# A change to a kernel

A Trainium2 kernel in Tile. Each change is traced through the code before it is run; then its result is given, and at the end why.

## The inputs

From the reference program:

~~~python
D_MODEL = 1024
BATCH = 1
SEQ = 512
DEPTH = 1
N_HEADS_A = 8
HEAD_DIM = 64
N_KV_GROUPS = 2
Q_PER_GROUP = N_HEADS_A // N_KV_GROUPS
D_ATTN = N_HEADS_A * HEAD_DIM
D_KV = N_KV_GROUPS * HEAD_DIM
CMP_BLOCK = 32
CMP_STRIDE = 16
CMP_HIDDEN = 256
SLC_BLOCK = 64
N_SELECT = 16
N_LOCAL = 2
WINDOW = 512
Q_CHUNK = 128
ATTN_SCALE = HEAD_DIM ** -0.5
NEG = -1e30
FORCE_SCORE = 1e4
D_RNN = D_MODEL
N_RNN_BLOCKS = 16
RNN_BLOCK = D_RNN // N_RNN_BLOCKS
CONV_WIDTH = 4
LRU_C = 8.0
D_FF = 4 * D_MODEL
EPS = 1e-6
IN_SIZES = (D_ATTN, D_KV, D_KV, D_KV, D_KV, D_KV, D_KV, N_HEADS_A * 3, D_RNN, D_RNN, D_MODEL, D_MODEL)
IN_SPLITS = tuple(int(v) for v in np.cumsum(IN_SIZES)[:-1])
D_IN = int(sum(IN_SIZES))
kernel_name = "hybrid_nsa_rglru_gated_block"
~~~

The reference program's inputs, by name, type and shape:

~~~text
x: float32 [1, 512, 1024]
norm1_w: float32 [1, 1024]
w_in: float32 [1, 1024, 5400]
cmp_pos_k: float32 [1, 32, 64]
cmp_pos_v: float32 [1, 32, 64]
cmp_k_w1: float32 [1, 2048, 256]
cmp_k_w2: float32 [1, 256, 64]
cmp_v_w1: float32 [1, 2048, 256]
cmp_v_w2: float32 [1, 256, 64]
conv_w: float32 [1, 4, 1024]
conv_b: float32 [1, 1024]
lru_w_a: float32 [1, 16, 64, 64]
lru_b_a: float32 [1, 1024]
lru_w_i: float32 [1, 16, 64, 64]
lru_b_i: float32 [1, 1024]
lru_lambda: float32 [1, 1024]
w_up_attn: float32 [1, 512, 1024]
w_up_rnn: float32 [1, 1024, 1024]
w_out: float32 [1, 1024, 1024]
norm2_w: float32 [1, 1024]
mlp_w1: float32 [1, 1024, 4096]
mlp_w2: float32 [1, 4096, 1024]
final_norm_w: float32 [1024]
~~~

## The kernel

This version passes the check below.

~~~python
from contextlib import ExitStack
import concourse.bass as bass
import concourse.tile as tile
from concourse import mybir
from concourse._compat import with_exitstack
F32 = mybir.dt.float32
F32R = mybir.dt.float32r
BF16 = mybir.dt.bfloat16
NW = 10
AF = mybir.ActivationFunctionType
OP = mybir.AluOpType
AX = mybir.AxisListType
P = 128
S = 512
D = 1024
KD = D // P
NH = 8
NG = 2
DH = 64
NT = S // P
NCB = 32
EPS = 1e-6
ASC = DH ** -0.5
NEG = -1e30
FT = 32
CDF = 1
NTMP = 13
NWARM = 10
DMA_AHEAD = 5
CONV_AHEAD = 2
AV_LAG = 2
PORD = (1, 5, 6, 2, 7, 4, 3)
PLAST = (1, 5, 6, 2, 7, 4, 3)
SDVE = (15, 103)
PW = (1, 5, 6, 2, 7, 4, 3)
UORD = (0, 4, 1, 5, 2, 6, 3, 7)
WLO = "dd" * 14
HSEQ = "0PP1PP2PP3P"
TD = 2
QL = 6
YPOOL = (0,)
ML = 6
KLP = "dp"
QLP = "dd"
HLO = "dd"
ELO = "dd" * 7
LLO = "dd" * 14
PARTS = 2
MID = "kvSTcccccccc"
HPT = "mm"
HQD = 4
KPD = 3
XLO = "pd"
XHI = "ad"
XA, XB = 4, 20
XSTEP = 2
XN = 3
SCT = "av"
CDEL = 0
CLO = "ppdd" * 4
GSTEP = (2,) * 16
VEC = {}
_o = 0
for _n, _w in (("n1", 8), ("n2", 8), ("cw", 32), ("cb", 8), ("ba", 8), ("bi", 8), ("lam", 8)):
    VEC[_n] = (_o, _o + _w)
    _o += _w
NVEC = _o
RORDER = [(0, 0)] + [x for c in range(1, 8) for x in ((0, c), (1, c - 1))] + [(1, 7)]
@with_exitstack
def kernel_body(ctx: ExitStack, tc: tile.TileContext, a, out: bass.AP):
    nc = tc.nc
    pe, act, dve, pool, sp = nc.tensor, nc.scalar, nc.vector, nc.gpsimd, nc.sync
    const = ctx.enter_context(tc.tile_pool(name="const", bufs=1))
    ring = ctx.enter_context(tc.tile_pool(name="ring", bufs=1))
    wpool = ctx.enter_context(tc.tile_pool(name="wpool", bufs=3))
    tmp = ctx.enter_context(tc.tile_pool(name="tmp", bufs=NTMP))
    small = ctx.enter_context(tc.tile_pool(name="small", bufs=4))
    psum = ctx.enter_context(tc.tile_pool(name="psum", bufs=2, space=bass.MemoryType.PSUM))
    ctx.enter_context(tc.manual_schedule(engines={nc.tensor.engine, nc.sync.engine}))
    def f(x):
        return x.bitcast(F32)
    RING = {"X": 16, "A": 8, "B": 8, "R": 16, "T": 8}
    def rt(tag, name, dt=F32):
        return ring.tile([P, S], dt, name=name, tag=tag, bufs=RING[tag])
    def tt(name, shape=None, dt=F32):
        return tmp.tile(shape or [P, S], dt, name=name, tag="tmp")
    def wt(name, dt=F32R):
        return wpool.tile([P, 1024], dt, name=name, tag="w", bufs=NW)
    def pt(tag, name, shape=None):
        return psum.tile(shape or [P, S], F32, name=name, tag=tag)
    def st(name, shape):
        return small.tile(shape, F32, name=name)
    warm = const.tile([P, S], BF16, name="warm")
    dve.memset(warm, 0.0)
    tiny = const.tile([P, 1], F32, name="tiny")
    dve.memset(tiny, 0.0)
    act.activation(tiny, tiny, AF.Exp)
    wps = pt("av", "warm_ps")
    for _ in range(NWARM):
        pe.matmul(wps, lhsT=warm[:, 0:P], rhs=warm, start=True, stop=True)
    vec = const.tile([P, NVEC], F32, name="vec")
    sp.dma_start(vec, a["vec"])
    def v(n, c, k=1):
        o = VEC[n][0] + c * k
        return vec[:, o:o + k]
    jobs = []
    def job(src, n=1024, lo="dd", hi="aa"):
        jobs.append((src, n, lo + hi))
    for t in range(4):
        job(None)
    job(a["wz"][0])
    job(a["wz"][1])
    VK = ((0, 3), (3, 6), (6, 8))
    for k0, k1 in VK:
        job(a["wv"][:, k0 * 280:k1 * 280], (k1 - k0) * 280)
    job(a["wz"][2])
    job(a["wz"][3])
    mid = {"g": [a["wz"][t] for t in range(20, 36)], "c": [a["cw1"][c] for c in range(8)]}
    for x in MID:
        if x in mid:
            job(mid[x].pop(0), lo=CLO[2 * (7 - len(mid["c"])):][:2] if x == "c" else "dd")
    for w in mid["g"]:
        job(w)
    tail = [a["wz"][4 + 2 * c + kind] for kind, c in RORDER] + [a["wua"][n] for n in range(4)]
    for n, w in enumerate(tail):
        if XA <= n < XB:
            job(w, lo=XLO, hi=XHI)
        else:
            job(w)
    for j in UORD:
        job(a["wur"][j])
    WHEAD = len(jobs)
    for n, p in enumerate(PW):
        for u in range(2):
            jobs.append((("w", p, u), 1024, WLO[4 * n + 2 * u:][:2] + "aa"))
    CH = [[2 * n, 2 * n + 1] for n in range(6)] + [[12, 13, 14, 15]]
    NC = len(CH)
    CH = dict(enumerate(CH), w=[100, 101, 102, 103])
    units = ["h0", "h1", "h2", "h3"]
    for n in range(NC - 1):
        prods = list(PORD)
        units += [(n, prods.pop(0), 0) if x == "P" else f"h{4 * n + 4 + int(x)}" for x in HSEQ]
    units += [f"h{b}" for b in range(FT - 4, FT)]
    units += [(NC - 1, p, u) for p in PLAST for u in range(2)]
    LHEAD = len(jobs) + len(units) - 14
    for n, x in enumerate(units):
        if isinstance(x, str):
            job(a["w1"][int(x[1:])], lo=HLO)
        elif x[0] < NC - 1:
            jobs.append((x, 1024, ELO[2 * PORD.index(x[1]):][:2] + "aa"))
        else:
            jobs.append((x, 1024, LLO[2 * (n - len(units) + 14):][:2] + "aa"))
    raws, convs = {}, {}
    nxt = {"dma": 0, "conv": 0, "use": 0}
    def dma_to(i):
        while nxt["dma"] <= min(i, len(jobs) - 1):
            n = nxt["dma"]
            src, w, _ = jobs[n]
            if isinstance(src, tuple):
                if src[0] == NC - 1 and PLAST.index(src[1]) == 2 and nxt["use"] <= LHEAD:
                    break
                if src[0] == "w" and PW.index(src[1]) == 2 and nxt["use"] <= WHEAD:
                    break
                p_dma(*src)
                nxt["dma"] += 1
                continue
            if n >= 4:
                hi = wt("whi")
                pool.dma_start(hi[:, :w], src)
                raws[n] = hi
                nxt["dma"] += 1
                continue
            r = wt("wraw", F32)
            raws[n] = r
            if n < 4:
                for h in range(2):
                    k = 2 * n + h
                    sp.dma_start(xT[k], a["xT"][k])
                    sp.dma_start(r[:, h * S:(h + 1) * S], a["wq"][k])
            nxt["dma"] += 1
    def split(hi, lo, src, eng="d", he="a"):
        if he == "a":
            act.copy(hi, src)
        else:
            dve.tensor_copy(hi, src)
        (pool if eng == "p" else dve).tensor_tensor(lo, src, f(hi), op=OP.subtract)
    def conv_to(i, parts=1):
        while nxt["conv"] <= min(i, len(jobs) - 1):
            n = nxt["conv"]
            src, w, eng = jobs[n]
            dma_to(n)
            if not isinstance(src, tuple):
                hi, lo = raws[n], wt("wlo")
                act.activation(lo[:, :w], f(hi[:, :w]), AF.Copy, scale=-1.0)
                pool.dma_start(lo[:, :w], src, accum_op=OP.add)
                convs[n] = (hi, lo)
            else:
                hi = wt("whi")
                lo = wt("wlo")
                q = -(-w // (2 * parts)) * 2
                for m in range(parts):
                    sl = slice(m * q, min(w, (m + 1) * q))
                    if isinstance(jobs[n][0], tuple):
                        fn = lambda hi=hi, lo=lo, sl=sl, n=n, eng=eng, m=m: p_conv(jobs[n][0], m, hi[:, sl], lo[:, sl], eng[m])
                    else:
                        fn = lambda hi=hi, lo=lo, sl=sl, n=n, eng=eng, m=m: split(hi[:, sl], lo[:, sl], raws[n][:, sl], eng[m % 2], eng[2 + m % 2])
                    if m == 0:
                        fn()
                    else:
                        defer(m, fn)
                convs[n] = (hi, lo)
            nxt["conv"] += 1
    RPOS = {0: [(0, 0)], 1: [(0, 1)], 2: [(1, 1)], 3: [(1, 0)]}
    RW = {0: [(0, 0)], 1: [(0, 1)], 2: [(1, 1), (1, 0)]}
    if PW[1] == 2:
        RW = {0: [(0, 0)], 1: [(1, 0)], 2: [(0, 1), (1, 1)]}
    RLAST = {0: [(0, 0)], 1: [(0, 1)], 2: [(1, 1), (1, 0)]}
    BUSE = {1: (0, 0), 5: (0, 0), 6: (0, 0), 7: (0, 1), 2: (1, 0), 4: (0, 0), 3: (1, 1)}
    PREP = {5: ((0, 0), (0, 1), (0, 0)), 6: ((0, 0), (1, 1), (0, 0)), 7: ((0, 1), (1, 1), (0, 1)),
            4: ((0, 0), (1, 0), (0, 0))}
    AFTER = {1: (5,), 5: (6, 7), 6: (4,)}
    braw = {}
    def p_dma(n, prod, u):
        last = n == NC - 1
        pos = (PW if n == "w" else PLAST if last else PORD).index(prod)
        prs = CH[n][2 * u:2 * u + 2]
        if n == "w":
            if pos == 2 and u == 0:
                for x, y in RW[2][::-1] if RW[2][0] == (1, 1) else RW[2]:
                    for pr in CH[n]:
                        braw[pr, x, y] = rt("R", f"braw{pr}_{x}{y}")
            for x, y in RW.get(pos, ()):
                if pos < 2:
                    r = wt("wraw", F32)
                for m, pr in enumerate(prs):
                    if pos < 2:
                        braw[pr, x, y] = r[:, m * S:(m + 1) * S]
                    sp.dma_start(braw[pr, x, y], a["wo"][pr - 100, x, y])
            return
        for x, y in (RLAST if last else RPOS).get(pos, ()):
            for pr in prs:
                r = rt("R" if last and x else "B", f"braw{pr}_{x}{y}")
                sp.dma_start(r, a["w2"][pr * 2 + x, y])
                braw[pr, x, y] = r
    def p_conv(key, m, hi, lo, eng):
        n, prod, u = key
        pr = CH[n][2 * u + m]
        split(hi, lo, braw[(pr,) + BUSE[prod]], eng)
        for nx in AFTER.get(prod, ()):
            o, i0, i1 = (braw[(pr,) + k] for k in PREP[nx])
            pool.tensor_tensor(o, i0, i1, op=OP.subtract)
    def wnext():
        i = nxt["use"]
        nxt["use"] += 1
        conv_to(i)
        dma_to(i + DMA_AHEAD)
        conv_to(i + CONV_AHEAD, PARTS)
        return convs.pop(i) if i in convs else raws[i]
    lanes = []
    deferred = []
    step = [3]
    slot = [0]
    def defer(n, fn):
        deferred.append((slot[0] + n, fn))
    def tick():
        slot[0] += 1
        due = [x for x in deferred if x[0] <= slot[0]]
        deferred[:] = [x for x in deferred if x[0] > slot[0]]
        for _, fn in due:
            fn()
        for ln in list(lanes):
            if next(ln, "end") == "end":
                lanes.remove(ln)
    def drain():
        while lanes or deferred:
            tick()
    xT = [rt("T", f"xT{k}") for k in range(KD)]
    dma_to(3)
    ones = const.tile([P, P], F32, name="ones")
    dve.memset(ones, 1.0)
    ident = const.tile([P, P], F32, name="ident")
    pool.affine_select(ident, ones, pattern=[[-1, P]], compare_op=OP.is_equal, fill=0.0,
                       base=0, channel_multiplier=1)
    mhalf = const.tile([P, NT], F32, name="mhalf")
    dve.memset(mhalf, -0.5)
    def ss_mm(sqs, nt, name):
        ps = pt("av", name + "_ss", [P, nt])
        n = len(sqs)
        for m, sq in enumerate(sqs):
            for i in range(nt):
                pe.matmul(ps[:, i:i + 1], lhsT=sq[:, i * P:(i + 1) * P], rhs=ones[:, 0:1],
                          start=(m == 0 and i == 0), stop=(m == n - 1), skip_group_check=True)
        return ps
    def ss_pow(ps, nt, power, name, r=None):
        ms = st(name + "_ms", [P, nt])
        dve.tensor_scalar(ms, ps, 1.0 / D, EPS, op0=OP.mult, op1=OP.add)
        if r is None:
            r = st(name + "_r", [P, nt])
        if power == -1:
            dve.reciprocal(r, ms)
        else:
            pool.tensor_tensor(r, ms, mhalf[:, :nt], op=OP.pow)
        return r
    def ss_bcast(r, nt, name):
        pb = pt("av", name + "_b", [P, nt * P])
        for i in range(nt):
            pe.matmul(pb[:, i * P:(i + 1) * P], lhsT=r[:, i:i + 1].to_broadcast([P, P]), rhs=ident,
                      start=(i == 0), stop=True, skip_group_check=True)
        return pb
    sqa = tt("sqa")
    qps = [pt("mm", "q0"), pt("mm", "q1"), pt("s", "q2"), pt("s", "q3")]
    rb = const.tile([P, S], F32, name="rb")
    xwh, xwl, wq = [], [], []
    for k in range(KD):
        if k % 2 == 0:
            raw = raws[k // 2]
            wh2 = wt("whi")
            wl2 = wt("wlo")
            nxt["use"] += 1
            nxt["conv"] += 1
        hs = slice((k % 2) * S, (k % 2 + 1) * S)
        xh = rt("R", f"xwh{k}", F32R)
        xl = rt("R", f"xwl{k}", F32R)
        act.copy(wh2[:, hs], raw[:, hs])
        act.activation(xh, xT[k], AF.Identity, scale=v("n1", k))
        dve.tensor_tensor(wl2[:, hs], raw[:, hs], f(wh2[:, hs]), op=OP.subtract)
        dve.scalar_tensor_tensor(xl, xT[k], v("n1", k), f(xh), op0=OP.mult, op1=OP.subtract)
        if k == 0:
            pool.tensor_tensor(sqa, xT[k], xT[k], op=OP.mult)
        else:
            sq = tt("sq")
            act.activation(sq, xT[k], AF.Square)
            pool.tensor_tensor(sqa, sqa, sq, op=OP.add)
        xwh.append(xh)
        xwl.append(xl)
        wq.append((wh2[:, hs], wl2[:, hs]))
    rc = const.tile([P, NT], F32, name="rc")
    rch = const.tile([P, NT], F32, name="rch")
    for k in range(KD):
        for t in range(3):
            for j in range(4):
                cs = slice(j * P, (j + 1) * P)
                l_, r_ = ((wq[k][0], xwh[k]), (wq[k][1], xwh[k]), (wq[k][0], xwl[k]))[t]
                pe.matmul(qps[j], lhsT=l_[:, cs], rhs=r_, start=(k == 0 and t == 0),
                          stop=(k == KD - 1 and t == 2))
        if k == 5:
            ss = ss_mm([sqa], NT, "n1")
            rs_ = ss_pow(ss, NT, -0.5, "n1", rc)
            dve.tensor_scalar(rch, rc, 0.5, None, op0=OP.mult)
        if k == 6:
            rb_ps = ss_bcast(rs_, NT, "n1")
            act.copy(rb, rb_ps)
    dma_to(4 + 3)
    conv_to(5)
    xnh, xnl = [], []
    for k in range(KD):
        xnh.append(rt("X", f"xnh{k}", F32R))
        xnl.append(rt("X", f"xnl{k}", F32R))
    def xn_lane():
        for k in range(KD):
            x32 = tt("x32")
            dve.scalar_tensor_tensor(x32, xT[k], v("n1", k), rb, op0=OP.mult, op1=OP.mult)
            act.copy(xnh[k], x32)
            pool.tensor_tensor(xnl[k], x32, f(xnh[k]), op=OP.subtract)
            yield
    qs = [rt("A", f"qs{h}", F32R) for h in range(NH)]
    def q_evac(j):
        q32 = tt("q32")
        dve.tensor_tensor(q32, qps[j], rb, op=OP.mult)
        e, o = qs[2 * j], qs[2 * j + 1]
        act.copy(e[0:64], q32[0:64])
        act.copy(o[64:128], q32[64:128])
        (pool if QLP[0] == "p" else dve).tensor_tensor(e[64:128], q32[0:64], f(e[0:64]), op=OP.subtract)
        (pool if QLP[1] == "p" else dve).tensor_tensor(o[0:64], q32[64:128], f(o[64:128]), op=OP.subtract)
    def unit_mm(ps, w, ah, al, ks, first=True, last=True, sl=slice(0, S), o=0, ticks=True):
        wh, wl = w
        n = len(ks)
        for i, k in enumerate(ks):
            c = slice(o + i * P, o + (i + 1) * P)
            pe.matmul(ps, lhsT=wh[:, c], rhs=ah[k][:, sl], start=(first and i == 0), stop=False)
            pe.matmul(ps, lhsT=wl[:, c], rhs=ah[k][:, sl], start=False, stop=False)
            pe.matmul(ps, lhsT=wh[:, c], rhs=al[k][:, sl], start=False, stop=(last and i == n - 1))
            if ticks and i % step[0] == step[0] - 1 and i < n - 1:
                tick()
    def full_unit(ah, al, name, evac, tag="mm"):
        w = wnext()
        ps = pt(tag, name)
        unit_mm(ps, w, ah, al, range(KD))
        evac(ps)
        tick()
    def z_unit(name, evac, tag="mm"):
        full_unit(xnh, xnl, name, evac, tag)
    def xw_unit(name, evac, tag):
        full_unit(xwh, xwl, name, evac, tag)
    o1 = tt("o1", [P, NT, NCB])
    pool.memset(o1, 1.0)
    m01 = const.tile([P, NT, NCB], F32, name="m01")
    pool.affine_select(m01, o1, pattern=[[P, NT], [-16, NCB]], compare_op=OP.is_ge, fill=0.0,
                       base=-31, channel_multiplier=1)
    mneg = const.tile([P, NT, NCB], F32, name="mneg")
    tri = const.tile([P, P], BF16, name="tri")
    pool.affine_select(tri, warm[:, 0:P], pattern=[[-1, P]], compare_op=OP.is_ge, fill=NEG,
                       base=0, channel_multiplier=1)
    identb = const.tile([P, P], BF16, name="identb")
    uc = const.tile([P, 8], F32, name="uc")
    ac = const.tile([P, 8], F32, name="ac")
    hb = const.tile([P, 16], F32, name="hb")
    def constants():
        dve.tensor_scalar(mneg, m01, 1e30, -1e30, op0=OP.mult, op1=OP.add)
        dve.tensor_copy(identb, ident)
        o = VEC["ba"][0]
        dve.tensor_scalar(hb, vec[:, o:o + 16], 0.5, None, op0=OP.mult)
        lam = vec[:, VEC["lam"][0]:VEC["lam"][1]]
        ez, sv, s2, ser = (st(n, [P, 8]) for n in ("ez", "sv", "s2", "ser"))
        dve.scalar_tensor_tensor(ez, lam, -1.0, lam, op0=OP.mult, op1=OP.max)
        act.activation(ez, ez, AF.Exp, scale=-1.0)
        yield
        dve.tensor_scalar(sv, ez, 2.0, None, op0=OP.add)
        dve.reciprocal(sv, sv)
        dve.tensor_tensor(sv, ez, sv, op=OP.mult)
        dve.tensor_tensor(s2, sv, sv, op=OP.mult)
        yield
        dve.tensor_scalar(ser, s2, 1.0 / 17, None, op0=OP.mult)
        for n in (15, 13, 11, 9, 7, 5, 3):
            dve.scalar_tensor_tensor(ser, ser, 1.0 / n, s2, op0=OP.add, op1=OP.mult)
            if n in (13, 9):
                yield
        dve.scalar_tensor_tensor(ser, ser, 1.0, sv, op0=OP.add, op1=OP.mult)
        yield
        dve.tensor_scalar(s2, lam, -1.0, 0.0, op0=OP.mult, op1=OP.max)
        dve.scalar_tensor_tensor(ser, ser, 2.0, s2, op0=OP.mult, op1=OP.add)
        dve.tensor_scalar(uc, ser, 2.0, None, op0=OP.mult)
        dve.tensor_scalar(ac, ser, -4.0, None, op0=OP.mult)
    kh, kl = {}, {}
    def k_evac(ps, br):
        k32 = tt("k32")
        dve.tensor_tensor(k32, ps, rb, op=OP.mult)
        for g in range(NG):
            rs, ro = slice(g * 64, g * 64 + 64), slice(64 - g * 64, 128 - g * 64)
            h = rt("B", f"kh{br}{g}", F32R)
            l = rt("B", f"kl{br}{g}", F32R)
            act.copy(h[rs], k32[rs])
            act.copy(h[ro], k32[rs])
            (pool if KLP[0] == "p" else dve).tensor_tensor(l[rs], k32[rs], f(h[rs]), op=OP.subtract)
            if KLP[1] == "a":
                act.copy(l[ro], f(l[rs]))
            else:
                (pool if KLP[1] == "p" else dve).tensor_tensor(l[ro], k32[rs], f(h[rs]), op=OP.subtract)
            kh[br, g], kl[br, g] = h, l
    def q_lane():
        for j in range(4):
            q_evac(j)
            yield
    lanes.append(q_lane())
    xw_unit("k0", lambda ps: k_evac(ps, 0), "t")
    xw_unit("k1", lambda ps: k_evac(ps, 1), "t")
    lanes.append(xn_lane())
    vs = [const.tile([P, 2, NG, P], F32R, name=f"vs{i}", tag="vs", bufs=NT) for i in range(NT)]
    gt = const.tile([P, NT, 24], F32, name="gt")
    vps = [pt("mm", "v0"), pt("mm", "v1"), pt("s", "v2"), pt("s", "v3")]
    for k0, k1 in VK:
        wh, wl = wnext()
        for k in range(k0, k1):
            ws = slice((k - k0) * 280, (k - k0 + 1) * 280)
            for i in range(NT):
                isl = slice(i * P, (i + 1) * P)
                o_ = vps[i][:, :280]
                pe.matmul(o_, lhsT=xwh[k][:, isl], rhs=wh[:, ws], start=(k == 0), stop=False)
                pe.matmul(o_, lhsT=xwh[k][:, isl], rhs=wl[:, ws], start=False, stop=False)
                pe.matmul(o_, lhsT=xwl[k][:, isl], rhs=wh[:, ws], start=False, stop=(k == KD - 1))
        tick()
    for i in (2, 3, 0, 1):
        pv = vps[i][:, 0:256].rearrange("p (b g d) -> p b g d", b=2, g=NG)
        act.activation(vs[i][:, :, :, 0:64], pv, AF.Copy, scale=rc[:, i:i + 1])
        act.activation(gt[:, i, :], vps[i][:, 256:280], AF.Tanh, scale=rch[:, i:i + 1])
        for b in range(2):
            dve.scalar_tensor_tensor(vs[i][:, b, :, 64:128], pv[:, b], rc[:, i:i + 1], f(vs[i][:, b, :, 0:64]),
                                     op0=OP.mult, op1=OP.subtract)
        dve.tensor_scalar(gt[:, i, :], gt[:, i, :], 0.5, 0.5, op0=OP.mult, op1=OP.add)
    lanes.append(constants())
    cw2k = const.tile([P, 2, P], F32, name="cw2k")
    sp.dma_start(cw2k, a["cw2k"])
    cw2v = const.tile([P, 2, DH], F32, name="cw2v")
    sp.dma_start(cw2v, a["cw2v"])
    kcd = const.tile([P, NG, 2, NCB], F32R, name="kcd")
    vcs = const.tile([2 * NCB, NG, P], F32R, name="vcs")
    ready = {}
    def gelu_t(x, t):
        act.activation(t, x, AF.Square)
        dve.tensor_scalar(t, t, 0.044715, 1.0, op0=OP.mult, op1=OP.add)
        dve.tensor_tensor(t, t, x, op=OP.mult)
        act.activation(t, t, AF.Tanh, scale=0.7978845608028654)
    def big(name, shape, dt=F32):
        return const.tile(shape, dt, name=name, tag="big", bufs=2)
    T = [big(f"T{w}", [P, 16, NG, NCB]) for w in range(2)]
    posr = const.tile([P, 2, 16], F32, name="posr")
    sp.dma_start(posr, a["pos"])
    sel = const.tile([P, DH], F32, name="sel")
    pool.tensor_tensor(sel, ident[:, 0:DH], ident[:, DH:P], op=OP.add)
    for w in range(2):
        for g in range(NG):
            pool.tensor_copy(T[w][:, :, g, NCB - 1], posr[:, w, :])
    tc_ = {}
    def t_evac(ps, w):
        for g in range(NG):
            rs = slice(g * 64, g * 64 + 64)
            for hf in range(2):
                sl = slice(hf, hf + 1)
                pv = ps[rs].rearrange("p (n s) -> p n s", s=16)
                rv = rb[rs].rearrange("p (n s) -> p n s", s=16)
                for m in range(2):
                    o_ = T[w][hf * 64:hf * 64 + 64, m * 8:m * 8 + 8, g, 0:NCB - 1].rearrange("p j n -> p n j")
                    dve.tensor_tensor(o_, pv[:, m:m + NCB - 1, hf::2], rv[:, m:m + NCB - 1, hf::2], op=OP.mult)
        for c in range(4):
            t = ring.tile([P, 4, 2, DH], F32R, name=f"tc{c}", tag="T", bufs=8)
            src = T[w][:, c * 4:c * 4 + 4].rearrange("p j g n -> p j (g n)")
            act.copy(t[:, :, 0], src)
            dve.tensor_tensor(t[:, :, 1], src, f(t[:, :, 0]), op=OP.subtract)
            tc_[w, c] = t
    def cmp_finish(hp, w):
        hs = tt("hs", [P, 2 * P])
        act.copy(hs, hp)
        for _ in range(HQD):
            yield
        hq = pt("t", "hq", [P, 2, NG, NCB])
        for hf in range(2):
            pe.matmul(hq[:, hf].rearrange("p g n -> p (g n)"), lhsT=hs[:, hf * P:hf * P + P], rhs=sel,
                      start=(hf == 0), stop=True, skip_group_check=True)
        hx = tt("hx", [P, 2, NG, NCB])
        t1 = tt("ht1", [P, 2, NG, NCB])
        act.copy(t1, hq)
        for hf in range(2):
            dve.tensor_scalar(hx[:, hf], t1[:, hf], t1[:, hf, 0, NCB - 1:NCB], None, op0=OP.add)
        yield
        act.activation(t1, hx, AF.Square)
        dve.tensor_scalar(t1, t1, 0.044715, 1.0, op0=OP.mult, op1=OP.add)
        dve.tensor_tensor(t1, t1, hx, op=OP.mult)
        yield
        act.activation(t1, t1, AF.Tanh, scale=0.7978845608028654)
        dve.tensor_scalar(t1, t1, 0.5, 0.5, op0=OP.mult, op1=OP.add)
        dve.tensor_tensor(hx, hx, t1, op=OP.mult)
        for _ in range(KPD):
            yield
        if w == 0:
            kp = pt("t", "kp", [P, NG * NCB])
            for hf in range(2):
                pe.matmul(kp, lhsT=cw2k[:, hf, :], rhs=hx[:, hf].rearrange("p g n -> p (g n)"),
                          start=(hf == 0), stop=(hf == 1))
            kpv = kp.rearrange("p (g n) -> p g n", g=NG)
            act.copy(kcd[:, :, 0], kpv)
            dve.tensor_tensor(kcd[:, :, 1], kpv, f(kcd[:, :, 0]), op=OP.subtract)
        else:
            vp = pt("t", "vp", [NCB, NG, DH])
            for g in range(NG):
                for hf in range(2):
                    pe.matmul(vp[:, g, :], lhsT=hx[:, hf, g, :], rhs=cw2v[:, hf, :],
                              start=(g == 0 and hf == 0), stop=(hf == 1), skip_group_check=True)
            for m in range(2):
                rs = slice(m * NCB, (m + 1) * NCB)
                act.copy(vcs[rs, :, 0:64], vp)
                dve.tensor_tensor(vcs[rs, :, 64:128], vp, f(vcs[0:NCB, :, 0:64]), op=OP.subtract)
        yield
        ready["c", w] = True
    def cmp_units():
        for w in range(2):
            hp = pt(HPT, f"hid{w}", [P, 2 * P])
            for c in range(4):
                ws = wnext()
                for jj in range(4):
                    for m in range(2):
                        pe.matmul(hp, lhsT=tc_[w, c][:, jj].rearrange("p l n -> p (l n)"),
                                  rhs=ws[m][:, jj * 256:jj * 256 + 256],
                                  start=(c == 0 and jj == 0 and m == 0), stop=(c == 3 and jj == 3 and m == 1))
                if c == 3:
                    lanes.append(cmp_finish(hp, w))
                yield
    ath = [rt("T", f"ath{k}", F32R) for k in range(4)]
    atl = [rt("T", f"atl{k}", F32R) for k in range(4)]
    def av_evac(av, g, i):
        up = tt("up", [64, S])
        act.copy(up, av[64:128])
        a32 = tt("a32", [P, 2, P])
        avv = av[0:64].rearrange("p (j e t) -> p j e t", j=2, e=2)
        upv = up.rearrange("p (j e t) -> p j e t", j=2, e=2)
        for e in range(2):
            dve.tensor_tensor(a32[e * 64:(e + 1) * 64], avv[:, :, e, :], upv[:, :, e, :], op=OP.add)
        def fin():
            for j in range(2):
                c = g * 2 + j
                cs = slice(i * P, (i + 1) * P)
                act.copy(ath[c][:, cs], a32[:, j, :])
                dve.tensor_tensor(atl[c][:, cs], a32[:, j, :], f(ath[c][:, cs]), op=OP.subtract)
        defer(1, fin)
    pcs = {}
    def cmp_probs(i):
        while ("c", 0) not in ready:
            yield
        for _ in range(CDEL):
            yield
        sc = pt(SCT, "sc", [P, NH, 2, NCB])
        for h in range(NH):
            g = h // 4
            pe.matmul(sc[:, h], lhsT=qs[h][:, i * P:(i + 1) * P], rhs=kcd[:, g],
                      start=(h == 0), stop=True, skip_group_check=True)
        pc = small.tile([P, NH, NCB], F32, name="pc", bufs=1)
        dve.scalar_tensor_tensor(pc, sc[:, :, 1], ASC, mneg[:, i, None, :].to_broadcast([P, NH, NCB]),
                                 op0=OP.mult, op1=OP.add)
        dve.scalar_tensor_tensor(pc, sc[:, :, 0], ASC, pc, op0=OP.mult, op1=OP.add)
        mx = st("cmx", [P, NH])
        dve.tensor_reduce(mx, pc, op=OP.max, axis=AX.X)
        dve.tensor_tensor(pc, pc, mx[:, :, None].to_broadcast([P, NH, NCB]), op=OP.subtract)
        yield
        act.activation(pc, pc, AF.Exp)
        yield
        dve.tensor_tensor(pc, pc, m01[:, i, None, :].to_broadcast([P, NH, NCB]), op=OP.mult)
        sm = st("csm", [P, NH])
        dve.tensor_reduce(sm, pc, op=OP.add, axis=AX.X)
        dve.tensor_scalar(sm, sm, 1e-20, None, op0=OP.max)
        dve.reciprocal(sm, sm)
        dve.tensor_tensor(sm, sm, gt[:, i, 0:24:3], op=OP.mult)
        dve.tensor_tensor(pc, pc, sm[:, :, None].to_broadcast([P, NH, NCB]), op=OP.mult)
        yield
        pcs[i] = pc
    items = [(i, g, br) for i in range(NT) for g in range(NG) for br in range(2)]
    probs = {}
    def s_lane():
        for n, (i, g, br) in enumerate(items):
            nk = (i + 1) * P
            hpb = min(4, S // nk)
            while n - len([x for x in ready if x[0] == "tr"]) > 1:
                yield
            mx = st("mx", [P, 4])
            nb = st("nb", [P, 4])
            sm = st("sm", [P, 4])
            heads = []
            per = S // nk if i < 2 else 1
            if i >= 2 and n % 2:
                store = [big("pr", [P, 2, 512]) for _ in range(2)]
                heads = [store[r // 2][:, r % 2, 0:nk] for r in range(4)]
            else:
                store = [tt("pr", [P, per, nk]) for _ in range(4 // per)]
                heads = [store[r // per][:, r % per, :] for r in range(4)]
            for h0 in range(0, 4, hpb):
                sb = pt("s", "sb", [P, hpb, nk])
                for r in range(hpb):
                    h = g * 4 + h0 + r
                    q_ = qs[h][:, i * P:(i + 1) * P]
                    pe.matmul(sb[:, r, :], lhsT=q_, rhs=kh[br, g][:, 0:nk], start=(r == 0), stop=False,
                              skip_group_check=True)
                    pe.matmul(sb[:, r, :], lhsT=q_, rhs=kl[br, g][:, 0:nk], start=False, stop=False,
                              skip_group_check=True)
                pe.matmul(sb[:, :, i * P:nk], lhsT=identb, rhs=tri[:, None, :].to_broadcast([P, hpb, P]),
                          start=False, stop=True, skip_group_check=True)
                hsl = slice(h0, h0 + hpb)
                dve.tensor_reduce(mx[:, hsl], sb, op=OP.max, axis=AX.X)
                dve.tensor_scalar(nb[:, hsl], mx[:, hsl], -ASC, None, op0=OP.mult)
                def exps(h0=h0, sb=sb, heads=heads, nb=nb, sm=sm, hpb=hpb):
                    for r in range(hpb):
                        c = slice(h0 + r, h0 + r + 1)
                        act.activation(heads[h0 + r], sb[:, r, :], AF.Exp, bias=nb[:, c], scale=ASC,
                                       accum_out=sm[:, c])
                defer(1, exps)
                last = h0 + hpb == 4
                if last:
                    def fin(n=n, i=i, g=g, br=br, sm=sm, heads=heads):
                        rr = st("rr", [P, 4])
                        dve.tensor_scalar(rr, sm, 1e-20, None, op0=OP.max)
                        dve.reciprocal(rr, rr)
                        dve.tensor_tensor(rr, rr, gt[:, i, g * 12 + br + 1:g * 12 + br + 11:3], op=OP.mult)
                        for r in range(4):
                            dve.tensor_scalar(heads[r], heads[r], rr[:, r:r + 1], None, op0=OP.mult)
                        probs[n] = heads
                    defer(2, fin)
                yield
        ready["s", 0] = True
    def tr_step(src, rows, w_, av, first, last, fin=None):
        tp = pt("t", "tp", [rows, 4, P])
        for r in range(4):
            pe.transpose(tp[:, r, :], src(r), ident)
        tpv = tp.rearrange("p r t -> p (r t)")
        if rows == P:
            th = tt("th", [rows, S], F32R)
            tl = tt("tl", [rows, S], F32R)
            split(th, tl, tpv)
            parts = (th, tl)
        else:
            th = tt("th", [2 * rows, S], F32R)
            act.copy(th[0:rows], tpv)
            dve.tensor_tensor(th[rows:2 * rows], tpv, f(th[0:rows]), op=OP.subtract)
            parts = (th,)
        def mm():
            for m, t in enumerate(parts):
                pe.matmul(av, lhsT=w_, rhs=t, start=(first and m == 0), stop=(last and m == len(parts) - 1))
            if fin:
                fin()
        defer(AV_LAG, mm)
    def tr_lane():
        for n, (i, g, br) in enumerate(items):
            while n not in probs:
                yield
            for _ in range(1 if n else TD):
                yield
            if br == 0:
                av = pt("av", "av")
            if g == 0 and br == 0:
                lanes.append(cmp_probs(i))
            heads = probs.pop(n)
            for kb in range(i + 1):
                tr_step(lambda r: heads[r][:, kb * P:(kb + 1) * P], P, vs[kb][:, br, g, :], av,
                        br == 0 and kb == 0, False)
                if kb == i:
                    ready["tr", n] = True
                yield
            if br == 1:
                while i not in pcs or ("c", 1) not in ready:
                    yield
                tr_step(lambda r: pcs[i][:, g * 4 + r, :], NCB, vcs[:, g, :], av, False, True,
                        lambda av=av, g=g, i=i: av_evac(av, g, i))
                yield
    tga, tgb = [], []
    def gate_evac(n, ps):
        t = rt("R", f"tg{n}")
        act.activation(t, ps, AF.Tanh, scale=0.5)
        (tga if n < 8 else tgb).append(t)
    cmp = cmp_units()
    ng = 0
    for x in MID + "g" * (16 - MID.count("g")):
        if x == "c":
            next(cmp)
            tick()
        elif x == "T":
            lanes.append(tr_lane())
        elif x == "S":
            lanes.append(s_lane())
        elif x == "k":
            xw_unit("kc", lambda ps: t_evac(ps, 0), "av")
        elif x == "v":
            xw_unit("vc", lambda ps: t_evac(ps, 1), "av")
        else:
            step[0] = GSTEP[ng]
            z_unit(f"g{ng}", lambda ps, n=ng: gate_evac(n, ps))
            ng += 1
    while ("s", 0) not in ready:
        tick()
    step[0] = XSTEP
    xc, gg = {}, {}
    def xr_evac(c, ps):
        x = rt("A", f"xc{c}")
        act.activation(x, ps, AF.Identity, scale=v("cw", c * 4 + 3), bias=v("cb", c))
        for sft in (1, 2, 3):
            dve.scalar_tensor_tensor(x[:, sft:], ps[:, :S - sft], v("cw", c * 4 + 3 - sft), x[:, sft:],
                                     op0=OP.mult, op1=OP.add)
        xc[c] = x
    def gr_evac(c, ps):
        x = rt("B", f"gr{c}")
        act.copy(x, ps)
        t = tt("gt1")
        act.activation(t, x, AF.Square)
        dve.tensor_scalar(t, t, 0.044715, 1.0, op0=OP.mult, op1=OP.add)
        def g1():
            dve.tensor_tensor(t, t, x, op=OP.mult)
            act.activation(t, t, AF.Tanh, scale=0.7978845608028654)
        def g2():
            dve.scalar_tensor_tensor(x, t, 1.0, x, op0=OP.add, op1=OP.mult)
            gg[c] = x
        defer(1, g1)
        defer(2, g2)
    lru = {}
    def lru_lane():
        while ("tr", len(items) - 1) not in ready:
            yield
        for c in range(KD):
            if c % 4 == 0:
                h = big("lwh", [P, 1024], F32R)
                l = big("lwl", [P, 1024], F32R)
                for q in range(2):
                    qsl = slice(q * 512, q * 512 + 512)
                    raw = tt("lwraw", [P, 512])
                    sp.dma_start(raw, a["lw"][c // 4][:, qsl])
                    split(h[:, qsl], l[:, qsl], raw)
                    yield
            while c not in xc:
                yield
            xh = tt("xch", dt=F32R)
            xl = tt("xcl", dt=F32R)
            split(xh, xl, xc[c])
            for _ in range(4):
                yield
            tr = tt("lt")
            if c < 4:
                ti = tt("lti")
            else:
                ti = const.tile([P, S], F32, name=f"lti{c}", tag="vs", bufs=NT)
            for w, t in ((0, tr), (1, ti)):
                cs = slice(((c % 4) * 2 + w) * P, ((c % 4) * 2 + w + 1) * P)
                ps = pt("s", f"lg{w}")
                pe.matmul(ps, lhsT=h[:, cs], rhs=xh, start=True, stop=False)
                pe.matmul(ps, lhsT=l[:, cs], rhs=xh, start=False, stop=False)
                pe.matmul(ps, lhsT=h[:, cs], rhs=xl, start=False, stop=True)
                act.activation(t, ps, AF.Tanh, scale=0.5, bias=hb[:, w * 8 + c:w * 8 + c + 1])
            def p1(c=c, tr=tr, ti=ti):
                dve.scalar_tensor_tensor(xc[c], ti, 1.0, xc[c], op0=OP.add, op1=OP.mult)
                act.activation(ti, tr, AF.Exp, scale=ac[:, c:c + 1], bias=ac[:, c:c + 1])
                act.activation(tr, tr, AF.Tanh, scale=uc[:, c:c + 1], bias=uc[:, c:c + 1])
            def p2(c=c, tr=tr, ti=ti):
                dve.tensor_scalar(tr, tr, 1e-30, None, op0=OP.max)
                dve.scalar_tensor_tensor(xc[c], ti, 1.0, xc[c], op0=OP.add, op1=OP.mult)
                lru[c] = (ti, tr)
            defer(1, p1)
            defer(2, p2)
            yield
            if c % 4 == 3:
                while c not in lru or c not in gg:
                    yield
                lanes.append(scan_lane(range(c - 3, c + 1)))
    rn = {}
    rnh, rnl = [None] * 8, [None] * 8
    def rn_split(c):
        rnh[c] = rt("X", f"rnh{c}", F32R)
        rnl[c] = rt("X", f"rnl{c}", F32R)
        act.activation(rnh[c], rn[c], AF.Copy, scale=0.25)
        dve.scalar_tensor_tensor(rnl[c], rn[c], 0.25, f(rnh[c]), op0=OP.mult, op1=OP.subtract)
    def scan_lane(cs):
        for c in cs:
            act.activation(lru[c][1], lru[c][1], AF.Sqrt)
        act.activation(tiny, tiny, AF.Tanh)
        yield
        for c in cs:
            aa, u = lru[c]
            dve.tensor_tensor(u, u, xc[c], op=OP.mult)
            dve.tensor_tensor_scan(aa, aa, u, 0.0, op0=OP.mult, op1=OP.add)
            dve.tensor_tensor(aa, aa, gg[c], op=OP.mult)
            rn[c] = aa
            if c >= 4:
                rn_split(c)
            yield
    lanes.append(lru_lane())
    for n, (kind, c) in enumerate(RORDER):
        if n == XN:
            step[0] = 3
        if kind:
            z_unit(f"gr{c}", lambda ps: gr_evac(c, ps))
        else:
            z_unit(f"xr{c}", lambda ps: xr_evac(c, ps))
    def rn_lane():
        for c in range(4):
            rn_split(c)
            yield
    lanes.append(rn_lane())
    for n in range(4):
        w = wnext()
        for jj in range(2):
            j = n * 2 + jj
            ps = pt(("mm", "t")[j % 2], f"ua{j}")
            unit_mm(ps, w, ath, atl, range(4), o=jj * 512)
            dve.scalar_tensor_tensor(tga[j], tga[j], 1.0, ps, op0=OP.add, op1=OP.mult)
            tick()
    drain()
    hp_, hf32 = {}, {}
    def combos(p, x, h, tags=("X", "X", "A")):
        e, q = hp_, hf32
        if x == 0:
            t = const.tile([P, S], F32R, name=f"ha{p}", tag="vs", bufs=NT)
            split(t[:, 0:256], t[:, 256:512], h[:, 0:256])
            sb = tt("sb")
            pool.tensor_tensor(sb[:, 0:256], h[:, 0:256], h[:, 256:512], op=OP.subtract)
            q[p] = (h, sb)
            e[p, 1] = (t[:, 0:256], t[:, 256:512])
            return
        h0, sb = q.pop(p)
        hh, hl = rt(tags[0], f"hh{p}", F32R), rt(tags[0], f"hl{p}", F32R)
        split(hh, hl, h)
        e[p, 2] = (hh[:, 0:256], hl[:, 0:256])
        e[p, 4] = (hh[:, 256:512], hl[:, 256:512])
        sa = tt("sa")
        en = dve if p in SDVE else pool
        en.tensor_tensor(sa[:, 0:256], h0[:, 256:512], h[:, 256:512], op=OP.add)
        en.tensor_tensor(sa[:, 256:512], sa[:, 0:256], h0[:, 0:256], op=OP.subtract)
        en.tensor_tensor(sb[:, 256:512], h[:, 0:256], sa[:, 256:512], op=OP.subtract)
        def fin():
            for t, tag, pr in ((sa, tags[1], (5, 6)), (sb, tags[2], (7, 3))):
                sh, sl = rt(tag, f"sh{p}", F32R), rt(tag, f"sl{p}", F32R)
                split(sh, sl, t)
                for m in range(2):
                    ms = slice(m * 256, (m + 1) * 256)
                    e[p, pr[m]] = (sh[:, ms], sl[:, ms])
        if CDF:
            defer(CDF, fin)
        else:
            fin()
    def ur_evac(j, ps):
        dve.scalar_tensor_tensor(tgb[j], tgb[j], 1.0, ps, op0=OP.add, op1=OP.mult)
        dve.tensor_tensor(tga[j], tga[j], tgb[j], op=OP.add)
        combos(100 + j % 4, j // 4, tga[j], ("A", "B", "X"))
    for j in UORD:
        full_unit(rnh, rnl, f"ur{j}", lambda ps: ur_evac(j, ps))
    x2 = [[None] * 2 for _ in range(NT)]
    for i in range(NT):
        for c in range(2):
            x2[i][c] = rt("T", f"x2_{i}{c}")
    for c in range(2):
        for i in range(NT):
            sp.dma_start(x2[i][c], a["xt"][i, c])
    fwb = [big(f"fwb{c}", [P, S]) for c in range(2)]
    for c in range(2):
        sp.dma_start(fwb[c], a["fw"][c:c + 1, :].to_broadcast([P, S]))
    ssq = const.tile([P, NT, 2], F32, name="ssq")
    r2 = const.tile([P, NT], F32, name="r2")
    hnh = [rt("R", f"hnh{j}", F32R) for j in range(KD)]
    hnl = [rt("R", f"hnl{j}", F32R) for j in range(KD)]
    def sumsq(i, c):
        junk = tt("junk")
        act.activation(junk, x2[i][c], AF.Square, accum_out=ssq[:, i, c:c + 1])
    def hn_lane(c, tags):
        for jj in range(4):
            j = c * 4 + jj
            tp = pt(tags[jj % len(tags)], f"xt{j}")
            for i in range(NT):
                pe.transpose(tp[:, i * P:(i + 1) * P], x2[i][c][:, jj * P:(jj + 1) * P], ident)
            act.activation(hnh[j], tp, AF.Identity, scale=v("n2", j))
            dve.scalar_tensor_tensor(hnl[j], tp, v("n2", j), f(hnh[j]), op0=OP.mult, op1=OP.subtract)
            yield
    def norm2():
        ms = st("n2_ms", [P, NT])
        dve.tensor_tensor(ms, ssq[:, :, 0], ssq[:, :, 1], op=OP.add)
        dve.tensor_scalar(ms, ms, 1.0 / D, EPS, op0=OP.mult, op1=OP.add)
        dve.reciprocal(r2, ms)
    bank = {}
    PTAG = {1: "s", 6: "s", 7: "s", 5: "t", 3: "t", 2: "av", 4: "av"}
    ADDS = {1: ((0, 0),), 6: ((0, 1),), 7: ((1, 0), (1, 1)), 5: ((1, 1),), 3: ((0, 1),), 2: ((0, 0),), 4: ((1, 0),)}
    LASTADD = {n: {y: p for p in o for y in ADDS[p]} for n, o in (("w", PW), (NC - 1, PLAST))}
    def p_mm(n, prod, u, q, w):
        wh, wl = w
        fresh = u == 0 and prod in (1, 5, 2, 4)
        end = 2 * u + 2 == len(CH[n])
        if fresh:
            bank[PTAG[prod], q] = pt(PTAG[prod], f"p{n}_{prod}{q}")
        ps = bank[PTAG[prod], q]
        for m in range(2):
            ah, al = hp_[CH[n][2 * u + m], prod]
            qs_ = slice(q * P, (q + 1) * P)
            ws = slice(m * S, (m + 1) * S)
            pe.matmul(ps, lhsT=ah[:, qs_], rhs=wh[:, ws], start=(fresh and m == 0), stop=False,
                      skip_group_check=True)
            pe.matmul(ps, lhsT=ah[:, qs_], rhs=wl[:, ws], start=False, stop=False, skip_group_check=True)
            pe.matmul(ps, lhsT=al[:, qs_], rhs=wh[:, ws], start=False, stop=(end and m == 1),
                      skip_group_check=True)
        if end:
            for t, c in ADDS[prod]:
                acc(n, 2 * t + q, c, ps, n in LASTADD and LASTADD[n][t, c] == prod)
        tick()
    def p_unit(n, prod, u):
        w = wnext()
        for q in range(2):
            p_mm(n, prod, u, q, w)
    def p_last(n, prod):
        ws = [wnext(), wnext()]
        for q in range(2):
            for u in range(2):
                p_mm(n, prod, u, q, ws[u])
    def h_evac(b, ps):
        h = tt("h32")
        act.activation(h, ps, AF.Relu)
        dve.tensor_tensor(h, h, h, op=OP.mult)
        combos(b // 2, b % 2, h)
    def h_unit(b):
        full_unit(hnh, hnl, f"h{b}", lambda ps: h_evac(b, ps))
    fins, pend = {}, []
    def flush():
        while pend:
            pend.pop(0)()
    def acc(n, i, c, ps, sq):
        dve.scalar_tensor_tensor(x2[i][c], ps, 0.5 if n == "w" else r2[:, i:i + 1], x2[i][c],
                                 op0=OP.mult, op1=OP.add)
        if n == NC - 1:
            flush()
        if not sq:
            return
        sumsq(i, c)
        if n == "w":
            return
        if i not in fins:
            m0 = st("n3_m0", [P, 1])
            dve.tensor_scalar(m0, ssq[:, i, c:c + 1], 1.0 / D, EPS, op0=OP.mult, op1=OP.add)
            xf = rt("R", f"xf{i}")
            pool.tensor_tensor(xf, x2[i][c], fwb[c], op=OP.mult)
            fins[i] = (c, m0, xf)
            return
        c0, m0, xf = fins[i]
        ms, rs = st("n3_ms", [P, 1]), st("n3_rs", [P, 1])
        dve.scalar_tensor_tensor(ms, ssq[:, i, c:c + 1], 1.0 / D, m0, op0=OP.mult, op1=OP.add)
        pool.tensor_tensor(rs, ms, mhalf[:, 0:1], op=OP.pow)
        def fin():
            y0, y1 = rt("R", f"y{i}0"), rt("R", f"y{i}1")
            if i in YPOOL:
                pool.tensor_tensor(y0, xf, rs.to_broadcast([P, S]), op=OP.mult)
            else:
                act.activation(y0, xf, AF.Copy, scale=rs)
            dve.scalar_tensor_tensor(y1, x2[i][c], rs, fwb[c], op0=OP.mult, op1=OP.mult)
            for cc, y in ((c, y1), (c0, y0)) if i in YPOOL else ((c0, y0), (c, y1)):
                sp.dma_start(out[i, cc], y)
        pend.append(fin)
    for n, p in enumerate(PW):
        if n == 6:
            lanes.append(hn_lane(0, ("mm",)))
        for u in range(2):
            p_unit("w", p, u)
    w01 = [wnext(), wnext()]
    h01 = [pt("mm", f"h{b}") for b in range(2)]
    hl_ = hn_lane(1, ("s", "av"))
    for b in range(2):
        unit_mm(h01[b], w01[b], hnh, hnl, range(4), last=False)
        tick()
    for _ in hl_:
        pass
    norm2()
    for b in range(2):
        unit_mm(h01[b], w01[b], hnh, hnl, range(4, 8), first=False, o=4 * P)
        h_evac(b, h01[b])
        tick()
    for x in units[2:]:
        if isinstance(x, str):
            h_unit(int(x[1:]))
        elif x[0] < NC - 1 or x[1] not in PLAST[QL:]:
            p_unit(*x)
        elif x[2] == 0:
            if x[1] == PLAST[ML]:
                ctx.enter_context(tc.manual_schedule(engines={pe.engine, sp.engine, act.engine, dve.engine, pool.engine}))
            p_last(*x[:2])
    flush()
    drain()
def kernel(**inputs):
    import numpy as np
    import concourse.bacc as _bacc
    import concourse.tile as _tile
    from concourse import mybir as _mybir
    from concourse.bass_utils import run_bass_kernel_spmd as _run
    g = {n: np.asarray(x) for n, x in inputs.items()}
    def cols(x):
        return x.reshape(-1, P).T
    def tiles(w):
        k, m = w.shape
        return np.ascontiguousarray(
            w.reshape(k // P, P, m // P, P).transpose(2, 1, 0, 3).reshape(m // P, P, k))
    w_in = g["w_in"][0]
    off = np.cumsum([0, 512, 128, 128, 128, 128, 128, 128, 24, 1024, 1024, 1024, 1024])
    sec = [w_in[:, off[i]:off[i + 1]] for i in range(12)]
    arr = {}
    arr["xT"] = g["x"][0].T.reshape(KD, P, S)
    arr["vec"] = np.concatenate(
        [cols(g["norm1_w"][0]), cols(g["norm2_w"][0]),
         g["conv_w"][0].reshape(4, KD, P).transpose(2, 1, 0).reshape(P, 32),
         cols(g["conv_b"][0]), cols(g["lru_b_a"][0]), cols(g["lru_b_i"][0]), cols(g["lru_lambda"][0])], axis=1)
    arr["wq"] = sec[0].reshape(KD, P, 512)
    xr, gr = tiles(sec[8]), tiles(sec[9])
    arr["wz"] = np.concatenate(
        [tiles(sec[3]), tiles(sec[5]), tiles(sec[1]), tiles(sec[2]),
         np.stack([xr, gr], axis=1).reshape(16, P, D), tiles(sec[10]), tiles(sec[11])], axis=0)
    wv = np.concatenate([sec[4], sec[6], sec[7]], axis=1)
    arr["wv"] = wv.reshape(KD, P, 280).transpose(1, 0, 2).reshape(P, KD * 280)
    cw1 = []
    for n in ("cmp_k_w1", "cmp_v_w1"):
        cw1.append(g[n][0].reshape(4, 4, P, 256).transpose(0, 2, 1, 3).reshape(4, P, 1024))
    arr["cw1"] = np.concatenate(cw1, axis=0)
    w2k = g["cmp_k_w2"][0].reshape(2, P, DH).transpose(1, 0, 2)
    arr["cw2k"] = np.concatenate([w2k, w2k], axis=2)
    arr["cw2v"] = g["cmp_v_w2"][0].reshape(2, P, DH).transpose(1, 0, 2)
    pos = [g[n][0].reshape(16, 2, DH).transpose(1, 2, 0).reshape(P, 1, 16) for n in ("cmp_pos_k", "cmp_pos_v")]
    arr["pos"] = np.concatenate(pos, axis=1)
    lw = np.zeros((KD, P, 2, P), np.float32)
    for w, n in enumerate(("lru_w_a", "lru_w_i")):
        b = g[n][0].reshape(KD, 2, DH, DH)
        for h in range(2):
            lw[:, h * DH:(h + 1) * DH, w, h * DH:(h + 1) * DH] = b[:, h]
    arr["lw"] = lw.reshape(2, 4, P, 256).transpose(0, 2, 1, 3).reshape(2, P, 1024)
    ua = tiles(g["w_up_attn"][0])
    arr["wua"] = ua.reshape(4, 2, P, 512).transpose(0, 2, 1, 3).reshape(4, P, 1024)
    arr["wur"] = tiles(g["w_up_rnn"][0])
    arr["wo"] = g["w_out"][0].reshape(2, 4, P, 2, S).transpose(1, 0, 3, 2, 4)
    arr["w1"] = tiles(g["mlp_w1"][0])
    arr["w2"] = g["mlp_w2"][0].reshape(FT, P, 2, S).transpose(0, 2, 1, 3)
    arr["xt"] = g["x"][0].reshape(NT, P, 2, S).transpose(0, 2, 1, 3)
    arr["fw"] = g["final_norm_w"].reshape(2, S)
    nc = _bacc.Bacc("TRN2", target_bir_lowering=False, num_devices=1)
    arrays, aps = {}, {}
    for n, x in arr.items():
        x = np.ascontiguousarray(x)
        arrays[f"in_{n}_dram"] = x
        aps[n] = nc.dram_tensor(f"in_{n}_dram", x.shape, _mybir.dt.from_np(x.dtype), kind="ExternalInput").ap()
    o = nc.dram_tensor("out_0_dram", (NT, 2, P, S), F32, kind="ExternalOutput").ap()
    with _tile.TileContext(nc) as tc:
        kernel_body(tc, aps, o)
    r = _run(nc, [arrays], core_ids=[0])
    y = np.asarray(r.results[0]["out_0_dram"])
    return np.ascontiguousarray(y.transpose(0, 2, 1, 3).reshape(1, S, D))
~~~

## The check

Each version is built for the chip and then run in the instruction-level simulator with its race detector on. The run must end, and the outputs must be finite and agree with the reference within bounds. A version can fail by a data race, a semaphore race, a deadlock, NaN or inf, wrong values, a read of memory that it has not written, or a refusal by the build. The simulator fills memory that was never written with NaN and refuses most reads of bytes that still belong to an earlier tile. Tile gives a tile its slot at its first write; tiles of one tag take their slots in the order in which the code first writes them, while other ready work may be reordered; a deadlock over slots is found when the kernel is built. The race detector takes semaphore waits and drains, with what follows from them, as order. Queue order serves between TensorE's matmuls and transposes, except in the row-tile case below; on another engine it does not order a compute instruction's write after an earlier compute instruction's read, whatever the distance. It also counts as data races, when nothing orders them, two engines on one PSUM bank and 32-partition quadrant, reads included; two matmuls from different row tiles of one tiling mode into one bank and quadrant; and two Pool instructions in which different Q7 cores both read or both write the same 16 partitions, the cores being counted from each operand's start partition. A wait on an engine's compute instruction covers its earlier compute instructions. Most reads of SBUF or PSUM bytes last written under another tensor's name are refused, padding included.

## Change 1, to the kernel above

~~~diff
--- before.py
+++ after.py
@@ -76,7 +76,7 @@
     tmp = ctx.enter_context(tc.tile_pool(name="tmp", bufs=NTMP))
     small = ctx.enter_context(tc.tile_pool(name="small", bufs=4))
     psum = ctx.enter_context(tc.tile_pool(name="psum", bufs=2, space=bass.MemoryType.PSUM))
-    ctx.enter_context(tc.manual_schedule(engines={nc.tensor.engine, nc.sync.engine}))
+    ctx.enter_context(tc.manual_schedule(engines={pe.engine, sp.engine, act.engine, dve.engine, pool.engine}))
     def f(x):
         return x.bitcast(F32)
     RING = {"X": 16, "A": 8, "B": 8, "R": 16, "T": 8}
~~~

### Trace

1. The diff has one hunk. It replaces the engine set of the outer `tc.manual_schedule` (PE, SP) with `pe, sp, act, dve, pool`. No tile, tag, shape, index or PSUM bank changes. Only the order freedom of ACT, DVE and Pool is touched, over the whole kernel.

2. Names: `pe, act, dve, pool, sp = nc.tensor, ...` stands above the changed line, and `.engine` is read the same way in the later nested call near `PLAST[ML]`. That later call now names an equal set. How the builder treats the repeat is not shown. Data dependencies remain tracked, so no new unordered access appears from this.

3. The new condition is that ACT, DVE and Pool issue in code order. A first write that needs a slot then blocks everything behind it on its engine. This is safe only if every accessor that frees the slot is earlier in code, or does not depend on the blocked queue. The question for each tag is whether live tiles exceed `bufs` at a first write.

4. Tag `w`, `NW = 10`. A normal `wnext` at i holds hi for i..i+5 and lo for i..i+2, which is 9. Around WHEAD there are four `wraw` tiles plus three hi/lo pairs, which is 10. `w01` holds four pairs plus the hi of h4, which is 9. It fits in code order.

5. Tag `T`, 8 slots. `t_evac(1)` writes tc 4..7 and needs xT4..7 freed. `xn_lane` has had 3 ticks in the v loop, 2+1 in kc and 2 in vc, which is 8, so k=7 is already emitted. `ath` comes after both `ready["c", w]`, so it fits as well.

6. PSUM tags have 2 slots each. q0..q3 are evacuated by 4 of the 6 ticks in k0 and k1, before v0..v3. `sb` is read one tick later, before the next `sb`. `av` plus `sc` makes 2. Nothing blocks there.

7. Tag `tmp`, 13 slots. At lru c=3 there are 8 of lt/lti, 2 of xch/xcl and about 1 gt1, which is 11. Attention holds up to 6 `pr` and 4 th/tl, plus up and a32, which is 12. These are tight but within the limit.

8. Tag `X`, `RING["X"] = 16`. The xn tiles (16) are last read by the z_units of RORDER. `rn_split` takes 16 new ones: rnh0..7 and rnl0..7. After `drain()` all 16 slots hold rn tiles, and each `full_unit(rnh, rnl, f"ur{j}", ...)` reads all 16, up to the last, ur7.

9. UORD = (0, 4, 1, 5, 2, 6, 3, 7). Trip 0: `combos(100, 0, tga[0], ("A","B","X"))` uses the `vs` tag and `sb`, and takes no X. Trip 1 (j=4) runs `combos(100, 1, ...)`. hh/hl go to A, which is free since xc is dead. `defer(CDF, fin)` then runs fin at the tick closing that same unit.

10. In fin, the sa tiles go to B, free since gr is dead. Then `for t, tag, pr in (... (sb, tags[2], (7, 3)))` makes `rt("X", "sh100")` and `split(sh, sl, t)`, whose first write is `act.copy(hi, src)` on ACT. That is a 17th X tile. Can a slot free? It needs the last reader of some rnh or rnl, which is a matmul of ur7, emitted six units later.

11. Does ur7 depend on ACT work behind that copy? At trip 1, `wnext` had run `conv_to(i + CONV_AHEAD)`, so weights for trips 0..3 are converted. Trip 4's lo is made at trip 2's `wnext`: `act.activation(lo[:, :w], f(hi[:, :w]), AF.Copy, scale=-1.0)`, followed by the Pool accumulate DMA. In code order this activation sits after the blocked copy. PE is in code order too, so it stops at trip 4's wl matmul and never reaches ur7.

12. The cycle is: ACT's sh100 copy waits for an X slot; the slot waits for the ur7 matmuls; those follow trip 4's matmuls; these wait for lo from an activation queued behind the copy. DVE closes a second path: trip 2's `scalar_tensor_tensor` evacuation sits behind the subtraction that reads sh100, so `mm`, with two slots, also runs out. Before the change ACT and DVE could pass over the waiting split and serve the later conversions, which is what kept this order alive.

13. Remaining places: R for the `w` raws and the last group is gated by `nxt["use"] <= WHEAD` and `LHEAD`; main-loop X holds two groups of 8. Neither adds a fault.

14. Weighing: no race or wrong value arises, since dependencies are still tracked. The X-ring cycle does not depend on timing and needs only code order on ACT and PE. The forecast is a slot deadlock, found while building.

Verdict before the run: it deadlocks (chance of passing: 4 in 100).

### Result

The version deadlocked.

~~~text
DeadlockException: Deadlock detected!
Tile sh100_3790 (needed by I-3792, InstTensorCopy from kernel.py::183) is waiting for a slot of tag 'X' of pool 'ring' (bufs=16); all of that tag's slots are held by rnh0_3538, rnh1_3549, rnh2_3565, rnh3_3573, rnh4_3600, rnh5_3611, rnh6_3628, rnh7_3639, rnl0_3539, rnl1_3550, rnl2_3566, rnl3_3574, rnl4_3601, rnl5_3612, rnl6_3629, rnl7_3640.
Tile ur2_3886 (needed by I-3887, InstMatmult from kernel.py::380) is waiting for a slot of tag 'mm' of pool 'psum' (bufs=2); all of that tag's slots are held by ur1_3799, ur5_3837.
If the tiles on a line above must be live at the same time, raise bufs= for their tag or give some of them another tag.
  line 1091, in kernel: with _tile.TileContext(nc) as tc:
~~~

## Trying a fix

Steps 10 to 12 found it: `sh100_3790` waits on tag `X`, whose 16 slots are the `rnh` and `rnl` tiles; `ur2_3886` waits on `mm`, held by `ur1_3799` and `ur5_3837`. The repair needs another ring: `R` frees `tga` and `tgb` slots as the trips go.

~~~diff
--- before.py
+++ after.py
@@ -892,5 +892,5 @@
         dve.scalar_tensor_tensor(tgb[j], tgb[j], 1.0, ps, op0=OP.add, op1=OP.mult)
         dve.tensor_tensor(tga[j], tga[j], tgb[j], op=OP.add)
-        combos(100 + j % 4, j // 4, tga[j], ("A", "B", "X"))
+        combos(100 + j % 4, j // 4, tga[j], ("A", "B", "R"))
     for j in UORD:
         full_unit(rnh, rnl, f"ur{j}", lambda ps: ur_evac(j, ps))
~~~

Trip 1 has already released four `R` slots, for `tga[0]`, `tga[4]`, `tgb[0]` and `tgb[4]`, before `fin` takes two. Later, eight `sh` tiles plus eight `braw` make 16. `R` has no slack there. Counts of the other tags in code order fit. The remaining risk is a race in the new Pool order. Chance of passing: 82 in 100.

The patched version passed the check.

The run confirms that the move of the second split to `R` removes the deadlock, and the diff leaves the full code order in place; the patched version was not run on a chip. The feared race in the new Pool order did not appear. The patch gives up spare `R` slots: the first `hn` tiles now need slots that the `braw` tiles leave. The message also names a larger `bufs` for the tag, which was not tried.

## Why change 1 failed

By the check's text and the message, a first write waits for a slot; on an engine held to code order everything behind it then waits too. Before the change the same lines passed, because ACT, DVE and Pool were outside the first `manual_schedule`, so ready evacuations and conversions could go ahead of the waiting split.

On a chip. The build stops while the instructions are being ordered, so no program exists and nothing reaches a chip.

The trace in hindsight. The forecast was right; steps 8 to 10, with the second path of step 12, decided it. Step 11 is false in "so it stops at trip 4's wl matmul": trip 4 is ur2, and the message has it waiting for an `mm` slot, which its first matmul, the wh one, must take. Step 12 builds its main chain on that lo and puts the `mm` path second; the message prints the `mm` path. The lo activation is indeed queued behind the copy, but PE halts before needing it. The fits claimed in steps 4 and 13 for code beyond this point were not tested by the failing build; the patched version went through all of that code and passed.

To carry over. When an engine is put under code order, check at each first write of a full tag whether any holder can still be released. The build deadlocks when the last use of every holder needs work queued behind that write on the same engine, or behind an instruction on another ordered engine that waits for it.
